# A change to a kernel

A Trainium2 kernel in raw Bass. Each change is traced through the code before it is run; then its result is given, and at the end why.

## The inputs

From the reference program:

~~~python
D_MODEL = 1024
BATCH = 1
SEQ = 256
DEPTH = 1
EPS = 1e-6
NEG = -1e30
A_HEADS = 8
A_KV_HEADS = 2
A_HEAD_DIM = 64
WINDOW = 128
BLOCK = 128
N_BUCKETS = 32
MAX_DISTANCE = 128
B_HEADS = 8
Q_LORA = 384
KV_LORA = 256
NOPE_DIM = 64
ROPE_DIM = 32
V_DIM = 64
ROPE_THETA = 10000.0
A_WIDTH = A_HEADS * A_HEAD_DIM
B_WIDTH = B_HEADS * V_DIM
MIX_WIDTH = A_WIDTH + B_WIDTH
IN_SPLITS = (A_WIDTH, A_KV_HEADS * A_HEAD_DIM, A_KV_HEADS * A_HEAD_DIM, Q_LORA, KV_LORA, ROPE_DIM)
IN_WIDTH = sum(IN_SPLITS)
N_EXPERTS = 16
EXPERT_FF = 1024
CAPACITY_FACTOR = 2
DEPTH_2 = 2
N_MIXERS = 2
S5_GROUP = 16
S5_GROUPS = D_MODEL // S5_GROUP
S5_STATE = 64
S5_CHUNK = 128
DT_MIN = 1e-3
DT_MAX = 1e-1
FOX_HEADS = 16
FOX_HEAD_DIM = D_MODEL // FOX_HEADS
Q_BLOCK = 128
FGATE_B_LO = 2.0
FGATE_B_HI = 6.0
D_FF = 2816
CONV_W = 3
N_S5 = (DEPTH_2 + 1) // 2
N_FOX = DEPTH_2 // 2
_drawn_inputs = setup_inputs
def setup_inputs(seed=0):
    out = dict(first_inputs(seed))
    for name, value in second_inputs(seed + 1).items():
        if name != "x":
            out[name + "_2"] = value
    return out
def setup_inputs(seed=0):
    import zlib
    import numpy as np
    out = dict(_drawn_inputs(seed))
    spreads = {}
    factors = {'a_sink': 8.0,
     'norm_g_2': 8.0,
     'ada_b_2': 5.599,
     's5_lam_re_2': 64.0,
     's5_lam_im_2': 64.0,
     's5_log_dt_2': 64.0,
     's5_b_re_2': 64.0,
     's5_b_im_2': 64.0,
     's5_c_re_2': 64.0,
     's5_c_im_2': 64.0,
     'ffn_conv_b_2': 8.0,
     'final_g_2': 32.78}
    for name, (base, spread) in spreads.items():
        noise = np.random.default_rng([zlib.crc32(name.encode()), seed]).standard_normal(out[name].shape)
        drawn = base * np.exp(spread * noise) if base else spread * noise
        out[name] = __import__('jax').numpy.asarray(drawn.astype(out[name].dtype))
    for name, factor in factors.items():
        out[name] = (out[name] * factor).astype(out[name].dtype)
    return out
~~~

## The kernel

This version passes the check below. Parts that the changes do not touch are left out, as marked.

~~~python
from contextlib import ExitStack
import concourse.bass as bass
import numpy as np
from concourse import mybir
F32 = mybir.dt.float32
I32 = mybir.dt.int32
F32R = mybir.dt.float32r
ALU = mybir.AluOpType
ACT = mybir.ActivationFunctionType
AX = mybir.AxisListType
ds = bass.ds
P = 128
D = 1024
T = 256
# ... lines 15 to 38 left out
SL = 4
# ... lines 40 to 59 left out
CONST = {"ident": (0, 128), "anti": (128, 128), "mask": (256, 256), "sel4": (512, 32), "sel1": (544, 1),
         "slot": (545, 128), "rope": (673, 64), "onehot": (737, LINE), "inv13": (737 + LINE, 13),
         "inv24": (750 + LINE, 24), "half2": (774 + LINE, 2), "mask2": (776 + LINE, 2), "mask8": (778 + LINE, 8),
         "mask16": (786 + LINE, 16), "sel64": (802 + LINE, 64), "all": (0, 866 + LINE)}
def constants():
# ... lines 65 to 69 left out
    part("ident")[p, p] = 1
# ... lines 71 to 74 left out
    part("slot")[:] = (p % 32)[None, :]
# ... lines 76 to 91 left out
    part("mask8")[p, p // 16] = 1
    part("mask16")[p, p % 16] = 1
    part("sel64")[p, p % 64] = 1
    part("inv24")[:] = np.float32([1 / NOPE] * 8 + [1 / ROPE] * 8 + [1 / NOPE] * 8)
    return k
def weight_plan():
    order, slot_of, nth, before, high_slot = [], {}, {}, {}, {}
    uses, holds, at = [0] * SLOTS, [None] * SLOTS, 0
    def load(name, n=1, times=1, apart=False, to=None):
        nonlocal at
        at = at if to is None else to
        first = sum(k[0] == name for k in order)
        for i in range(first, first + n):
            order.append((name, i))
            slot_of[name, i], nth[name, i], before[name, i] = at, uses[at], [holds[at]]
            holds[at] = (name, i)
            uses[at] += times
            at = (at + 1) % SLOTS
            if apart:
                high_slot[name, i] = at
                before[name, i].append(holds[at])
                holds[at] = (name, i)
                at = (at + 1) % SLOTS
    for first in (4, 2, 0):
        load("w_in", 1, apart=True, to=first)
    uses[1::2] = [1] * 3
    load("qkvb", 2, to=4)
# ... lines 119 to 127 stand in the diff
    load("ada", 2, to=2)
    load("expert", 4, NE, to=0)
    uses[slot_of["expert", SLOTS - 1]] -= 1
    load("s5", 2, apart=True, to=4)
    load("ada", 8, to=2)
    load("s5", 1, apart=True, to=4)
    load("ada", 2, to=0)
    load("s5", 1, apart=True, to=2)
    load("ada", 2, to=0)
    load("s5", 1, apart=True, to=0)
    load("s5", 1, apart=True, to=4)
    load("up0", 2, NF // 2, to=2)
    load("down0", 2, NF // 2, to=0)
    load("fox", 1, apart=True, to=4)
    load("fox", 1, apart=True, to=2)
    for first in (0, 4, 2, 0):
        load("fox", 1, apart=True, to=first)
    load("fox", 1, apart=True, to=4)
    load("fox", 1, apart=True, to=2)
    load("up1", 2, NF // 2, to=0)
    load("down1", 2, NF // 2, to=4)
    return order, slot_of, nth, before, high_slot
def released(name, i):
    if name == "w_in":
        return "z_mm", 2 * (i + 1)
    if name == "ada":
        return "ada_mm", i + 1
# ... lines 155 to 169 left out
def build(nc, x, cons, cols, rows, relb, wrt, wff, bf16z, w_in, w_qb, w_kvb, w_o, w_gate, w_up, w_down, ada_w,
          s5_in, s5_glu, s5_out, braw, craw, fox_in, fox_out, up0, dn0, up1, dn1, final_g, out):
    order, slot_of, nth_of, before, high_slot = weight_plan()
    line_dram = nc.dram_tensor("bias_line", [AH, BANK], F32).ap()
    gate_dram = nc.dram_tensor("forget_sums", [FH, T], F32).ap()
    with ExitStack() as ctx:
# ... lines 176 to 178 left out
        def S(name):
            if name not in sems:
                sems[name] = ctx.enter_context(nc.semaphore(name))
            return sems[name]
        ps = ctx.enter_context(nc.psum_tensor("ps", [P, 8, BANK], F32))
# ... lines 184 to 193 left out
        kc = sb("kc", [P, CONST["all"][1]])
# ... lines 195 to 220 left out
        def K(name, rows_=P):
            a, n = CONST[name]
            return kc[0:rows_, a:a + n]
# ... lines 224 to 233 left out
        ident = K("ident")
# ... lines 235 to 319 left out
        to = Bt_[:, 0:1024].rearrange("p (s k q j) -> p s k q j", s=2, k=2, q=4)
# ... lines 321 to 336 left out
        fg = kc[:, CONST["mask"][0]:CONST["mask"][0] + D]
# ... lines 338 to 394 left out
        filled_sem = [S(f"slot{i}_filled") for i in range(SLOTS)]
        N_PARAMS = 6
        IDENT = CONST["ident"][1]
# ... lines 398 to 405 left out
        class Chain:
            def __init__(self, eng, name):
                self.eng, self.sem, self.n, self.i, self.per, self.m = eng, S(name), 0, None, 0, 0
            def __call__(self, ins):
                ins.then_inc(self.sem, 1)
                if self.i is None:
# ... lines 412 to 416 left out
            def mark(self, ins):
                ins.then_inc(self.sem, 1)
                if self.i is None:
# ... lines 420 to 433 left out
        def _(sp):
# ... lines 435 to 442 left out
            def load(s, n, src):
                sp.dma_start(ring[:, s, 0:n], src).then_inc(filled_sem[s], 16)
# ... lines 445 to 447 left out
            def expert(e, j):
                load(slot_of["expert", j], SLOT, block(expert_src[j // 2], e * 2 + j % 2))
            def ffn_tiles(k, i, first):
                for b in range(2):
                    for name, n, src, parts in ((f"up{k}", 2048, (up0, up1)[k], ("up_low",)),
                                                (f"down{k}", 1024, (dn0, dn1)[k], ("down_low",))):
                        if first:
# ... lines 455 to 459 left out
                        load(s, n, src[ds(i * 2 + b, 1)].rearrange("a p n -> p (a n)"))
            for name, i in order:
# ... lines 462 to 467 left out
                elif name == "ada":
                    load(begin(name, i), SLOT, block(ada_w, i))
                elif name == "qkvb":
                    load(begin(name, i), (3 * 768, 2 * 1024)[i], (w_qb, w_kvb)[i])
                elif name == "w_o":
                    load(begin(name, i), SLOT, block(w_o, i))
# ... lines 474 to 482 left out
                            expert(1, j)
                        with sp.Fori(2, NE) as e:
                            for j in range(SLOTS):
                                sp.wait_ge(S("expert_mm"), e * SLOTS + (j + 1 - SLOTS))
                                expert(e, j)
                elif name == "s5":
                    load(begin(name, i), SLOT, block((s5_in, s5_glu, s5_out)[i // 2], i % 2))
                elif name == "up0" and i == 0:
                    ffn_tiles(0, 0, True)
                    with sp.Fori(1, NF // 2) as i2:
                        ffn_tiles(0, i2, False)
                elif name == "fox":
                    load(begin(name, i), SLOT, block(fox_in, i) if i < 6 else block(fox_out, i - 6))
                elif name == "up1" and i == 0:
                    ffn_tiles(1, 0, True)
                    with sp.Fori(1, NF // 2) as i2:
                        ffn_tiles(1, i2, False)
            for t in range(NT):
                sp.wait_ge(S("final"), t + 1)
                sp.dma_start(out[0, t * P:(t + 1) * P, :], XN[:, t, :]).then_inc(S("out_written"), 16)
            sp.wait_ge(S("out_written"), 16 * NT)
        @block.tensor
        def _(pe):
            def filled(name, i, more=0):
                s = slot_of[name, i]
                pe.wait_ge(filled_sem[s], filled_at(name, i, more))
# ... lines 509 to 514 stand in the diff
                    pe.wait_ge(S("xn_first1"), max(1, k))
                for c in range(NC):
                    if c == NC // 2:
                        pe.wait_ge(S("xn_normed"), k + 1)
                        if k != 1:
                            pe.wait_ge(S("xn_normed1"), max(1, k))
                    for t in range(NT):
                        last = pe.transpose(ps[:, c // 2, (c % 2) * T + t * P:(c % 2) * T + t * P + P],
                                            XN[:, t, c * P:c * P + P], ident)
                    if c % 2:
                        last.then_inc(S("xn_turned"), 1)
            def ht_ready(k):
                pe.wait_ge(S("ht_act"), k + 1)
                pe.wait_ge(S("ht_dve"), k + 1)
            def first_ready(k):
                pe.wait_ge(S("ht_act"), k + 1)
                pe.wait_ge(S("ht_low0"), SPLIT_TURNS.index(k) + 1)
            def second_ready(k):
                pe.wait_ge(S("ht_dve"), k + 1)
            def ada_product(n):
                m = n % STEPS
                w = filled("ada", n).rearrange("p (c n) -> p c n", c=NC)
                if n == 0:
                    pe.wait_ge(S("silu_c"), 1)
                elif m == 0:
                    pe.wait_ge(S("ada_copied"), n // STEPS)
                    pe.wait_ge(S("ada_kept"), n // STEPS)
                for c in range(NC):
                    j = c % 4
                    last = mm(ps[32 * j:32 * j + 32, 7, :], silz[:, c, STEPS - 1 - m:STEPS + 31 - m], w[:, c, :],
                              m == 0 and c < 4, m == STEPS - 1 and c >= 4, tile_position=(0, 32 * j))
                last.then_inc(S("ada_mm"), 1)
            def ada_turn(layer):
                pe.wait_ge(S("ada_copied"), layer + 1)
                for k in range(4):
                    last = mm(ps[:, 7, STEPS * k:STEPS * k + STEPS], adaS[:, layer % 2, k * P:k * P + P],
# ... lines 551 to 561 left out
            def rows_by_parts(name, i, lh, ll, banks, sem, turned=None, by_pairs=None):
                wh, wl = parts(name, i)
                quarters = [(t, c) for c in (0, 4) for t in range(NT)] if turned is not None else [(0, 0), (0, 4),
                                                                                                   (1, 0), (1, 4)]
                for n, (t, c0) in enumerate(quarters):
                    if c0 and not any(c for _, c in quarters[:n]):
                        part_ready(name, i, 1)
                        if turned is not None:
                            second_ready(turned)
                    for c in range(c0, c0 + 4):
                        if by_pairs and t == 0 and c % 2 == 0:
                            pe.wait_ge(S(by_pairs), c // 2 + 1)
                        for j, (l, w) in enumerate(((lh, wh), (ll, wh), (lh, wl))):
                            last = mm(ps[:, banks[t], :], l[:, c, t * P:t * P + P], w[:, c, :], c + j == 0,
# ... lines 576 to 578 left out
            def features(name, i, rh, rl, banks, sem, second_half=None, turned=None):
                wh, wl = parts(name, i)
                for n, (f, c0) in enumerate(((0, 0), (2, 0), (0, 4), (2, 4), (1, 0), (1, 4), (3, 0), (3, 4))):
                    if n == 2:
# ... lines 583 to 585 left out
                        if turned is not None:
                            second_ready(turned)
                    for c in range(c0, c0 + 4):
                        for j, (w, h) in enumerate(((wh, rh), (wl, rh), (wh, rl))):
                            last = mm(ps[:, banks[f // 2], (f % 2) * T:(f % 2) * T + T],
# ... lines 591 to 593 left out
            def gate_rows(layer, banks):
                for c in range(NC):
                    last = mm(ps[:, banks[c // 4], (c % 4) * P:(c % 4) * P + P],
                              mod[:, layer, 16 + c:17 + c].to_broadcast([P, P]), ident, True, True)
# ... lines 598 to 601 left out
            for n, (_, w) in enumerate(Z_COLS):
                wh, wl = (ringr[:, x_, 0:NC * w].rearrange("p (c n) -> p c n", c=NC)
                          for x_ in (high_slot["w_in", n], slot_of["w_in", n]))
                for t in range(NT):
                    for c in range(NC):
# ... lines 607 to 610 left out
                        for j, (l, w_) in enumerate(((XNr, wh), (hl, wh), (XNr, wl))):
                            last = mm(ps[:, 2 * n + t, 0:w], l[:, c, t * P:t * P + P], w_[:, c, 0:w], c + j == 0,
                                      c == 7 and j == 2)
                    last.then_inc(S("z_mm"), 1)
                if n == 0:
                    pe.wait_ge(S("params"), 16 * N_PARAMS)
                    mm(ps[0:AH, 6, 0:LINE], rb[:, :], K("onehot", BUCKETS + 1), True, True
                       ).then_inc(S("line_mm"), 1)
            ada_product(0)
# ... lines 620 to 622 left out
            for t in range(NT):
                for h in range(AH):
                    last = pe.transpose(ps[0:AD, 2 * t + h // 4, (h % 4) * P:(h % 4) * P + P],
                                        z[:, t, h * AD:h * AD + AD], ident)
                    if h % 4 == 3:
                        last.then_inc(S("qa_turned"), 1)
            for t in range(NT):
                for g in range(AKV):
                    last = pe.transpose(ps[0:AD, 4, (2 * t + g) * P:(2 * t + g) * P + P],
                                        z[:, t, Z_K + g * AD:Z_K + g * AD + AD], ident)
            last.then_inc(S("qa_turned"), 1)
            pe.wait_ge(S("zc_normed"), 1)
            for j in range(5):
                if j == 4:
                    pe.wait_ge(S("qa_copied"), 1)
                    pe.wait_ge(S("qk_split"), 1)
                for t in range(NT):
                    o = (j % 2) * T + t * P
                    last = pe.transpose(ps[:, (5, 6, 0)[j // 2], o:o + P], z[:, t, Z_CQ + j * P:Z_CQ + j * P + P],
                                        ident)
                if j in (1, 3, 4):
                    last.then_inc(S("c_turned"), 1)
            ada_product(1)
            pe.wait_ge(S("c_copied"), 5)
            pe.wait_ge(S("qa_copied"), 4)
            pe.wait_ge(S("qk_split"), 4)
            wq = filled("qkvb", 0)[:, 0:3 * 768].rearrange("p (c n) -> p c n", c=3)
            for t in range(NT):
                for n in range(2):
                    for c in range(3):
                        last = mm(ps[:, 2 * t + n, 0:384], cT[:, c, t * P:t * P + P],
                                  wq[:, c, 384 * n:384 * n + 384], c == 0, c == 2)
                    last.then_inc(S("qkv_mm"), 1)
            wk = filled("qkvb", 1)[:, 0:2 * 1024].rearrange("p (c n) -> p c n", c=2)
            pe.wait_ge(S("qk_split"), 5)
            for t in range(NT):
                for n in range(2):
                    if t == 1 and n == 1:
                        pe.wait_ge(S("qkv_copied"), 1)
                    for c in range(2):
                        last = mm(ps[:, (4, 5, 6, 0)[2 * t + n], :], cT[:, 3 + c, t * P:t * P + P],
                                  wk[:, c, BANK * n:BANK * n + BANK], c == 0, c == 1)
# ... lines 665 to 670 stand in the diff
                if g == 4:
                    ada_product(3)
                    ada_product(4)
                    pe.wait_ge(S("kb_normed"), 1)
                if g == 7:
                    pe.wait_ge(S("qb_copied"), 1)
                t = g // 2 % 2
                for h in range(4 * (g % 2), 4 * (g % 2) + 4):
                    src = qb[:, t, h * BQ:h * BQ + BQ] if g < 4 else kB[:, t, h, :]
                    last = pe.transpose(ps[0:BQ, g % 7, (h % 4) * P:(h % 4) * P + P], src, ident)
                last.then_inc(S("qb_turned" if g < 4 else "kb_turned"), 1)
            def scores(s):
                u, t, half, n = half_unit(s)
                for h in range(4 * (s % 2), 4 * (s % 2) + 4):
                    o = score(h, n)
                    if u < 2:
                        mm(o, qTa[:, h, t * P:t * P + P], kTa[:, h // 4, :], True, False)
                        mm(o, qTa[0:AD, h, t * P:t * P + P], kTl[0:AD, h // 4, :], False, False)
                        for L in (Lh, Ll):
                            last = mm(o, antiR, L[:, h, P * (1 - t):P * (1 - t) + T], False, L is Ll)
                    elif u < 4:
                        last = mm(o, qTb[0:BQ, h, t * P:t * P + P], kTb[0:BQ, h, :], True, True)
                    else:
                        f, r = (8 * half + h) // 2, h % 2
                        last = mm(o, fqT[64 * r:64 * r + 64, f, t * P:t * P + P],
                                  fkT[64 * r:64 * r + 64, f, 0:n], True, True)
                last.then_inc(S("scores_mm"), 1)
            def turn_probs(g):
# ... lines 699 to 702 left out
                for h in range(2):
                    for kb in range(n // P):
                        o = (2 * h + kb) * P
                        last = pe.transpose(ps[:, 4 + g % 2, o:o + P],
                                            Pex[:, 2 * (g % 4) + h, kb * P:kb * P + P], ident)
                last.then_inc(S("pt_turned"), 1)
            def outputs(g):
                u, t, half, n = half_unit(g // 2)
                pe.wait_ge(S("pt_copied"), g + 1)
                if g % 4 == 0 and u:
                    pe.wait_ge(S("o_copied"), u)
                pt = PT if u < 4 else PT2
                for hh in range(2):
                    h = 2 * (g % 4) + hh
                    for kb in range(n // P):
                        if u < 2:
                            v = z[:, kb, Z_V + AD * (h // 4):Z_V + AD * (h // 4) + AD]
                        elif u < 4:
                            v = kv[:, kb, P * h + NOPE:P * h + P]
                        else:
                            a = 512 * half + 64 * h
                            v = fv[:, kb, a:a + 64]
                        o = (2 * hh + kb) * P
                        last = mm(ps[:, 6, 64 * h:64 * h + 64], pt[:, g % 2, o:o + P], v, kb == 0,
                                  kb == n // P - 1)
                last.then_inc(S("pv_mm"), 1)
# ... lines 729 to 734 stand in the diff
                    if s < first + 6:
                        scores(s + 2)
                    between(s)
# ... lines 738 to 749 stand in the diff
            ada_product(7)
            first_ready(1)
            for i in range(2):
                rows_by_parts("w_o", i, XNr, wol, ((4, 5), (6, 0))[i], "wo_mm", turned=None if i else 1)
# ... lines 754 to 759 stand in the diff
                    last = mm(ps[:, 4, t * NE:t * NE + NE], HT[:, c, t * P:t * P + P], wr[:, c, :], c == 0, c == 7)
            last.then_inc(S("logits_mm"), 1)
            ada_product(10)
            pe.wait_ge(S("aff_ready"), 1)
            for t in range(NT):
                last = pe.transpose(ps[0:NE, 5, t * P:t * P + P], aff[:, t, :], ident)
# ... lines 766 to 776 stand in the diff
            def gather(half):
                for c in range(NC):
                    for t in range(NT):
                        for part in (xgh, xgl):
                            last = mm(ps[:, 4 + c // 2, (c % 2) * T:(c % 2) * T + T],
                                      part[:, t * D + c * P:t * D + c * P + P], GallR[:, t, half * T:half * T + T],
                                      t == 0 and part is xgh, t == 1 and part is xgl)
                    last.then_inc(S("xe_mm"), 1)
            gather(0)
            def expert(i, b):
                def at(per, add):
                    return i * (2 * per) + (b * per + add)
                zero = type(i) is int and i + b == 0
                def grouped(j, lhs, bank, first):
                    if j < SLOTS - 1:
                        w = filled("expert", j, i * 2 + b)
                    elif zero:
                        pe.wait_ge(S("extra_filled"), 16)
                        w = E_[:, :]
                    else:
                        w = filled("expert", j, i * 2 + (b - 1))
                    w = w.rearrange("p (c n) -> p c n", c=4)
                    for n in range(2):
                        for c in range(4):
                            last = mm(ps[32 * c:32 * c + 32, bank + n, :], lhs[:, c, :],
                                      w[:, c, BANK * n:BANK * n + BANK], first, not first,
                                      tile_position=(0, 32 * c))
                    last.then_inc(S("expert_mm"), 1)
                if type(i) is not int:
# ... lines 806 to 811 stand in the diff
                    grouped(j, rows[:, 4 * (j % 2):4 * (j % 2) + 4, :], 2 * (j // 2), j % 2 == 0)
                if type(i) is int and b:
                    pe.wait_ge(S("xe_copied"), 2 * NC)
                pe.wait_ge(S("gw_ready"), at(1, 1))
                for t in range(NT):
                    last = pe.transpose(ps[:, 7, t * P:t * P + P], Gw[:, t, :], ident)
                last.then_inc(S("sct_mm"), 1)
                for s_, (src, sem) in enumerate(((Gs, "g_copied"), (Us, "u_copied"))):
                    pe.wait_ge(S(sem), at(1, 1))
                    for f in range(NC):
# ... lines 822 to 827 stand in the diff
                pe.wait_ge(S("sct_copied"), at(1, 1))
                if b:
                    pe.wait_ge(S("table_ready"), i + 1)
                    for k in range(2):
                        for n in range(SL):
                            o = (k * SL + n) * S5P
                            last = mm(ps[:, 7, o:o + S5P], Bx[:, k, n, :], K("sel64"), True, True)
                    for q in range(4):
                        for k in range(2):
                            last = mm(ps[32 * q:32 * q + 32, 4, 0:SL * S5C], Bx[:, k, 0, 32 * q:32 * q + 32],
                                      OW[:, q, k, 0:SL, :].rearrange("p n c -> p (n c)"), k == 0, k == 1,
                                      tile_position=(0, 32 * q))
                    last.then_inc(S("table_mm"), 1)
                pe.wait_ge(S("y0_copied"), at(1, 1))
                pe.wait_ge(S("y1_copied"), at(1, 1))
                for n in range(2):
                    for t in range(NT):
                        mm(ps[:, 2 * n + t, :], ScT[:, t * P:t * P + P], Ys[:, BANK * n:BANK * n + BANK],
                           True, True).then_inc(S("scatter_mm"), 1)
                if b:
                    pe.wait_ge(S("bt_copied"), i + 1)
                    pe.wait_ge(S("kc_copied"), i + 1)
            expert(0, 0)
            gather(1)
            expert(0, 1)
# ... lines 853 to 859 stand in the diff
            pe.wait_ge(S("u_copied5"), 4)
            def bu(ct):
                pe.wait_ge(S("st_ready"), 2 * ct + 1)
                if ct:
                    pe.wait_ge(S("rot_in"), ct)
                for k in range(2):
                    for n in range(SL):
                        for q in range(4):
                            r = slice(32 * q, 32 * q + 32)
                            last = mm(ps[:, q, k * TJ:k * TJ + TJ], Bst[r, ct % 2, k, n, :],
                                      uP[r, ct, SL - 1 - n, :], n == 0, n == SL - 1, tile_position=(32 * q, 0))
                last.then_inc(S("bu_mm"), 1)
            def near(ct):
                pe.wait_ge(S("near_ready"), 2 * ct + 2)
                if ct >= 2:
                    pe.wait_ge(S("y_copied"), ct - 1)
                for n in range(SL):
                    w = (SL - n) * TJ
                    mm(ps[:, 4 + ct % 2, n * TJ:T], Kx[:, ct % 2, n, :], uT[:, ct, 0:w], n == 0, False)
            def far(ct):
                pe.wait_ge(S("st_ready"), 2 * ct + 2)
                pe.wait_ge(S("rot_out"), ct + 1)
                for n in range(SL):
                    for k in range(2):
                        for q in range(4):
                            last = mm(ps[32 * q:32 * q + 32, 4 + ct % 2, n * TJ:n * TJ + TJ],
                                      Cst[:, ct % 2, q, k * SL + n, :], xst[:, ct % 2, q, k, 0:TJ], False, k == 1,
                                      tile_position=(0, 32 * q))
                last.then_inc(S("cy_mm"), 1)
            def ada_step(k):
                if k and k % STEPS == 0:
                    ada_turn((ADA_FIRST + k) // STEPS - 1)
                if k < ADA_STEPS - ADA_FIRST:
                    ada_product(ADA_FIRST + k)
            bu(0)
            for ct in range(NC):
                near(ct)
                for k in ADA_AT[ct][0]:
                    ada_step(k)
                if ct + 1 < NC:
                    bu(ct + 1)
                for k in ADA_AT[ct][1]:
                    ada_step(k)
                if ct == NC - 1:
                    pe.wait_ge(S("mod_ready"), 1)
                    pe.wait_ge(S("ada_kept"), LAYERS)
                    gate_rows(0, (6, 7))
                far(ct)
            pe.wait_ge(S("y_low"), 1)
            for i in range(2):
                features("s5", 2 + i, XNr, yl, (2 * i, 2 * i + 1), "glu_mm", None if i else "y_low")
            pe.wait_ge(S("gate_copied"), 1)
            for i in range(2):
# ... lines 913 to 919 stand in the diff
                    pe.wait_ge(S("up_low"), i * 2 + (NF * k + b + 1))
                    for a in range(2):
                        for c in range(NC):
                            if first and a == 0 and c == NC // 2:
                                second_ready(turned)
                            for j, (w, h) in enumerate(((uh, HTh), (ul, HTh), (uh, HTl))):
                                last = mm(ps[:, b, a * T:a * T + T], w[:, b, a, c * P:c * P + P], h[:, c, :],
                                          c + j == 0, c == NC - 1 and j == 2)
                    last.then_inc(S("up_mm"), 1)
                def down(i, b, closing=False):
                    pe.wait_ge(S("down_low"), i * 2 + (NF * k + b + 1))
                    pe.wait_ge(S("g_ready"), i * 2 + (NF * k + b + 1))
                    for n in range(2):
                        for t in range(NT):
                            for g, w in ((gh, dh), (gl, dh), (gh, dl)):
                                last = mm(ps[:, 4 + 2 * n + t, :], g[:, b, t * P:t * P + P],
                                          w[:, b, BANK * n:BANK * n + BANK], False, False)
                            if closing and n + t < 2:
                                closed(4 + 2 * n + t)
                    last.then_inc(S("down_mm"), 1)
                    if closing:
                        closed(7)
                def closed(b):
                    mm(ps[:, b, :], zb[0:1, 0:P], zb[0:1, :], False, True).then_inc(S("ffn_mm"), 1)
                first_ready(turned)
                up(0, 0, True)
                gate_rows(2 * k + 1, (2, 3))
                with pe.Fori(0, NF // 2 - 1) as i:
                    up(i, 1)
                    down(i, 0)
                    up(i + 1, 0)
# ... lines 951 to 959 stand in the diff
            for i in range(2):
                features("fox", 2 + i, XNr, foxl, (4 + 2 * i, 5 + 2 * i), "fox_mm")
            pe.wait_ge(S("fk_copied"), 1)
            for c in range(NC):
                last = mm(ps[0:FH, 4, 0:T], wf[:, c, :], HT[:, c, :], c == 0, c == NC - 1)
            last.then_inc(S("f_mm"), 1)
            pe.wait_ge(S("fq_copied"), 4)
            rows_by_parts("fox", 4, XNr, foxl, (0, 1), "fox_mm")
            pe.wait_ge(S("F_parts"), 2)
            pe.wait_ge(S("fk_copied"), 4)
            for t in range(NT):
                last = pe.transpose(ps[:, 5, t * FH:t * FH + FH], ft[0:FH, 0, t * P:t * P + P],
                                    K("ident")[0:FH, 0:FH])
            last.then_inc(S("f_mm"), 1)
            gate_rows(2, (6, 7))
            rows_by_parts("fox", 5, XNr, foxl, (2, 3), "fox_mm")
            pe.wait_ge(S("fv_copied"), 4)
            pe.wait_ge(S("gate_copied"), 3)
            def turn_heads(r):
                pe.wait_ge(S("o_copied"), 5 + r)
                if r == 1:
                    pe.wait_ge(S("o_high"), 1)
                for c in range(4):
                    last = pe.transpose(ps[:, O_BANKS[r], c * P:c * P + P],
                                        XN[:, r // 2, (4 * (r % 2) + c) * P:(4 * (r % 2) + c) * P + P], ident)
                last.then_inc(S("o_turned"), 1)
            def project(n, t, bank, r):
                pe.wait_ge(S("w_low"), 2 * (12 + n) + 2)
                pe.wait_ge(S("o_low"), 2 * t + r + 1)
                wh, wl = (ringr[:, s, :].rearrange("p (c n) -> p c n", c=NC)
                          for s in (high_slot["fox", 6 + n], slot_of["fox", 6 + n]))
                for c in range(4 * r, 4 * r + 4):
                    for j, (l, w) in enumerate(((oh, wh), (foxl, wh), (oh, wl))):
                        last = mm(ps[:, bank, :], l[:, c, t * P:t * P + P], w[:, c, :], c + j == 0,
                                  c == NC - 1 and j == 2)
# ... lines 995 to 1000 stand in the diff
                    pe.wait_ge(S("o_high"), 2)
                if s >= 14:
                    project(0, 0, 7, s - 14)
                if s == 15:
                    turn_heads(2)
            attention(8, out_between)
            project(1, 0, 2, 0)
            turn_heads(3)
            project(1, 0, 2, 1)
            for r in range(2):
                for n in range(2):
                    project(n, 1, 4 + n, r)
            ffn(1, 6)
        @block.scalar
        def _(act):
            own = Chain(act, "act_own")
            act.dma_start(kc[:, 0:IDENT], cons[:, 0:IDENT]).then_inc(S("ident_loaded"), 16)
            act.dma_start(pc[:, :], cols).then_inc(S("cols_loaded"), 16)
            act.dma_start(kc[:, IDENT:], cons[:, IDENT:]).then_inc(S("params"), 16)
            act.dma_start(pr[:, :], rows.partition_broadcast(P)).then_inc(S("params"), 16)
            act.dma_start(rb[:, :], relb).then_inc(S("params"), 16)
            act.dma_start(wr[:, :, :], wrt).then_inc(S("params"), 16)
            act.dma_start(wf[:, :, :], wff).then_inc(S("params"), 16)
            act.dma_start(zb[:, :], bf16z).then_inc(S("params"), 16)
            def root(k, before, value, scaled=True):
                own(act.activation(warm[:, :], ident[:, 0:1], ACT.Sqrt))
# ... lines 1027 to 1050 left out
            def ada_copy(layer):
                act.wait_ge(S("ada_mm"), STEPS * (layer + 1))
                act.activation(adaS[:, layer % 2, :], ps[:, 7, :], ACT.Copy).then_inc(S("ada_copied"), 1)
            def ada_keep(layer):
                act.wait_ge(S("ada_turned"), layer + 1)
                act.activation(modraw[:, layer, :].rearrange("p (m k) -> p k m", k=4),
                               ps[:, 7, 0:4 * STEPS].rearrange("p (k m) -> p k m", k=4), ACT.Copy
                               ).then_inc(S("ada_kept"), 1)
# ... lines 1059 to 1109 left out
                act.activation(cT[:, j, :], ps[:, (5, 6, 0)[j // 2], (j % 2) * T:(j % 2) * T + T], ACT.Copy,
                               scale=C("cq", j) if j < 3 else C("ckv", j - 3)).then_inc(S("c_copied"), 1)
            for g in range(8):
                if g == 6:
                    act.wait_ge(S("qkv_var"), 1)
                    act.activation(rs24[:, :, 0:16], ss24[:, :, 0:16], ACT.Sqrt).then_inc(S("qkv_std"), 1)
                act.wait_ge(S("qkv_mm"), g + 1)
                t, n = g // 2 % 2, g % 2
                if g < 4:
                    act.activation(qb[:, t, 384 * n:384 * n + 384], ps[:, g, 0:384],
                                   ACT.Copy).then_inc(S("qkv_copied"), 1)
                else:
                    act.activation(kv[:, t, BANK * n:BANK * n + BANK], ps[:, (4, 5, 6, 0)[g - 4], :],
                                   ACT.Copy).then_inc(S("qkv_copied"), 1)
            act.wait_ge(S("line_spread"), 16)
            act.activation(Lh[:, :, :], Lb[:, :, :], ACT.Copy)
            act.activation(antiR, K("anti"), ACT.Copy)
            act.wait_ge(S("qkv_var"), 2)
            act.activation(rs24[:, :, 16:24], ss24[:, :, 16:24], ACT.Sqrt).then_inc(S("qkv_std"), 1)
            for g in range(4):
                act.wait_ge(S("qb_turned"), g + 1)
                t, h = g // 2, 4 * (g % 2)
                act.activation(qTb[0:BQ, h:h + 4, t * P:t * P + P],
                               ps[0:BQ, g, :].rearrange("p (h t) -> p h t", h=4), ACT.Copy,
                               scale=C("qbg")[0:BQ]).then_inc(S("qb_copied"), 1)
            act.wait_ge(S("qkv_mm"), 8)
            for s in range(8):
# ... lines 1137 to 1145 stand in the diff
            act.activation(rs13[:, 0, 0:4], ss13[:, 0, 0:4], ACT.Sqrt).then_inc(S("qkv_std"), 1)
            act.dma_start(craw_[:, :], craw).then_inc(S("c_loaded"), 16)
            features_in(1, lambda c: C("outg", c), None, (XNr, wol))
            act.wait_ge(S("s5_mul"), 1)
            act.activation(tk[:, 5, :], tk[:, 3, :], ACT.Sin).then_inc(S("s5a"), 1)
            act.activation(tk[:, 6, :], tk[:, 4, :], ACT.Sin).then_inc(S("s5a"), 1)
            root(1, "x_added", 4)
            features_in(2, lambda c: C("ln2", c), None)
            act.wait_ge(S("xn_turned"), 12)
            act.activation(xgh, XNf, ACT.Copy).then_inc(S("rows_high"), 1)
            act.wait_ge(S("logit_max"), 1)
            for t in range(NT):
                last = act.activation(lg[:, t, :], ps[:, 4, t * NE:t * NE + NE], ACT.Exp, bias=rmx[:, 1, t:t + 1],
                                      accum_out=rmx[:, 2, t:t + 1])
                last.then_inc(S("logit_exp"), 1)
            ada_copy(1)
            ada_keep(1)
            act.wait_ge(S("ada_kept"), ADA_FIRST // STEPS)
            act.dma_start(adaS[:, :, :].rearrange("p k n -> p (k n)"), braw).then_inc(S("b_loaded"), 16)
            def gathered(half):
                for c in range(NC):
                    act.wait_ge(S("xe_mm"), half * NC + (c | 1) + 1)
                    act.activation(xeA[:, c, half * T:half * T + T], ps[:, 4 + c // 2, (c % 2) * T:(c % 2) * T + T],
                                   ACT.Copy, scale=C("ln2", c)).then_inc(S("xe_copied"), 1)
            gathered(0)
            def expert(i, b):
                def at(per, add):
                    return i * (2 * per) + (b * per + add)
                if type(i) is not int:
# ... lines 1175 to 1254 left out
            act.activation(GBs.rearrange("p (b n) -> p b n", b=2), ps[:, 6:8, :], ACT.Copy
                           ).then_inc(S("gate_copied"), 1)
# ... lines 1257 to 1261 left out
            def ffn(k, turned, layer, roots):
                def up_high(i, b, first=False):
                    name = f"up{k}"
                    act.wait_ge(filled_sem[slot_of[name, b]], filled_at(name, b, i))
                    if not first:
# ... lines 1267 to 1269 left out
                def down_high(i, b, first=False):
                    name = f"down{k}"
                    act.wait_ge(filled_sem[slot_of[name, b]], filled_at(name, b, i))
                    if not first:
# ... lines 1274 to 1283 left out
                act.activation(GB.rearrange("p (b n) -> p b n", b=2), ps[:, 2:4, :], ACT.Copy
                               ).then_inc(S("gate_copied"), 1)
                def tiles(i, ups, first=False, ahead=None):
                    for b in range(2):
# ... lines 1288 to 1293 left out
                        if b == 0:
                            down_high(i, 1, first)
                            if ahead is not None:
# ... lines 1297 to 1324 left out
            for j in range(4):
# ... lines 1326 to 1329 left out
                if j == 1:
                    act.wait_ge(S("gate_mm"), 3)
                    act.activation(GBx.rearrange("p (b n) -> p b n", b=2), ps[:, 6:8, :], ACT.Copy
                                   ).then_inc(S("gate_copied"), 1)
                    apart_high(act, 13)
                    own(act.activation(warm[:, :], ident[:, 0:1], ACT.Exp))
# ... lines 1336 to 1462 left out
        def _(v):
# ... lines 1464 to 1478 left out
            def features_in(k, scale, bias, split=None, amid=None):
                for c in range(4, 8):
                    v.wait_ge(S("xn_turned"), 4 * k + c // 2 + 1)
                    src = ps[:, c // 2, (c % 2) * T:(c % 2) * T + T]
                    if scale is None:
                        last = v.tensor_copy(HT[:, c, :], src)
                    elif bias is None:
# ... lines 1486 to 1668 left out
            def attention(first, between):
                maxima(first)
                maxima(first + 1)
                for s in range(first, first + 8):
                    probs_copied(2 * s)
                    probs_copied(2 * s + 1)
                    if s < first + 6:
# ... lines 1676 to 1780 left out
            for _r in range(CAP // 8):
# ... lines 1782 to 1789 left out
            for t in range(NT):
                last = tt(GallR[:, t, :].rearrange("p (e s) -> p e s", s=CAP),
                          K("slot")[:, 0:CAP].unsqueeze(1).to_broadcast([P, NE, CAP]),
                          bcast(posT[:, t, :], [P, NE, CAP]), ALU.is_equal)
            last.then_inc(S("gall_ready"), 1)
            def modulation(kept, a, b):
                v.wait_ge(S("ada_kept"), kept)
# ... lines 1797 to 1802 left out
            def expert(i, b):
                def at(per, add):
                    return i * (2 * per) + (b * per + add)
                for t in range(NT):
                    last = ts(Gw[:, t, :], K("slot"), posT[:, t, ds(i * 2 + b, 1)], aff[:, t, ds(i * 2 + b, 1)],
# ... lines 1808 to 1815 left out
                if b:
                    v.wait_ge(S("table_mm"), i + 1)
                    kc = Kc_[:, ds(i * (SL * S5C), SL * S5C)]
                    stt(kc[:, 0:S5C], K("mask16"), pc[:, ds(i + COLS["s5d"][0], 1)], ps[:, 4, 0:S5C], ALU.mult,
                        ALU.add)
                    v.tensor_copy(kc[:, S5C:SL * S5C], ps[:, 4, S5C:SL * S5C]).then_inc(S("kc_copied"), 1)
# ... lines 1822 to 1866 left out
            for ct in range(NC):
# ... lines 1868 to 1876 left out
                for s, turn in enumerate(turns(ct)):
                    last = tt(to[:, s], g, turn, ALU.mult)
# ... lines 1879 to 1881 left out
                tt(xst[:, b, :, 0, 1:TJ + 1], to[:, 0, 0], to[:, 1, 1], ALU.subtract)
                tt(xst[:, b, :, 1, 1:TJ + 1], to[:, 0, 1], to[:, 1, 0], ALU.add).then_inc(S("rot_out"), 1)
# ... lines 1884 to 1906 left out
            v.wait_ge(S("gate_copied"), 1)
            add_gated(GBs, (4, 5, 6, 7), "s5out_mm", 0)
            def ffn(k, turned, layer, roots):
# ... lines 1910 to 1926 left out
                def tiles(i, ups, ahead=None):
                    for b in range(2):
# ... lines 1929 to 1943 left out
                        if b == 0:
                            down_low(i, 1)
                            if ahead is not None:
# ... lines 1947 to 1955 left out
                v.wait_ge(S("gate_copied"), layer + 1)
# ... lines 1957 to 2004 left out
            v.wait_ge(S("gate_copied"), 3)
# ... lines 2006 to 2073 left out
~~~

## The check

Each version is built for the chip and then run in the instruction-level simulator with its race detector on. The run must end, and the outputs must be finite and agree with the reference within bounds. A version can fail by a data race, a semaphore race, a deadlock, NaN or inf, wrong values, a read of memory that it has not written, or a refusal by the build. The simulator fills memory that was never written with NaN and refuses most reads of bytes that still belong to an earlier tile.

## Change 1, to the kernel above

~~~diff
--- before.py
+++ after.py
@@ -119,9 +119,10 @@
     load("ada", 2, to=2)
     load("ada", 2, to=0)
     load("ada", 1, to=2)
+    load("ada", 1, to=3)
     load("w_o", 1, apart=True, to=4)
     load("w_o", 1, apart=True, to=0)
-    for slot in (3, 2, 3, 2, 3):
+    for slot in (2, 3, 2, 3):
         load("ada", 1, to=slot)
     order.append(("extra", 0))
     load("expert", 2, NE, to=4)
@@ -509,6 +510,9 @@
                 return ring[:, s, :]
             def mm(o, l, r, a, z_, **kw):
                 return pe.matmul(o, l, r, start=a, stop=z_, skip_group_check=True, **kw)
+            def keep_busy(n, bank):
+                for _r in range(n):
+                    mm(ps[:, bank, 0:T], ident, kc[:, 0:T], True, True)
             def turn(k):
                 pe.wait_ge(S("xn_first"), k + 1)
                 if k != 1:
@@ -665,6 +669,7 @@
                     last.then_inc(S("qkv_mm"), 1)
             ada_product(2)
             pe.wait_ge(S("qkv_copied"), 8)
+            keep_busy(2, 6)
             for g in range(8):
                 if g == 0:
                     pe.wait_ge(S("qb_rotated"), 2)
@@ -729,6 +734,8 @@
             def attention(first, between):
                 scores(first)
                 scores(first + 1)
+                if first == 8:
+                    keep_busy(8, 7)
                 for s in range(first, first + 8):
                     turn_probs(2 * s)
                     turn_probs(2 * s + 1)
@@ -738,12 +745,18 @@
                     outputs(2 * s)
                     outputs(2 * s + 1)
             pe.wait_ge(S("qb_copied"), 4)
+            ada_product(5)
+            keep_busy(3, 1)
             pe.wait_ge(S("kb_copied"), 4)
             def ada_between(s):
-                if s == 2:
-                    ada_product(5)
-                if s == 4:
+                if s == 1:
+                    pe.wait_ge(S("ada_copied"), 1)
+                    keep_busy(2, 7)
                     ada_turn(0)
+                if s == 3:
+                    pe.wait_ge(S("ada_kept"), 1)
+                if s in (3, 4, 6, 7):
+                    keep_busy(2, 7)
             attention(0, ada_between)
             ada_product(6)
             turn(1)
@@ -754,6 +767,7 @@
             for n in (8, 9):
                 ada_product(n)
             turn(2)
+            keep_busy(2, 6)
             ht_ready(2)
             for t in range(NT):
                 for c in range(NC):
@@ -766,11 +780,13 @@
             last.then_inc(S("logits_mm"), 1)
             ada_product(11)
             ada_turn(1)
+            keep_busy(2, 3)
             pe.wait_ge(S("pos_ready"), 1)
             for t in range(NT):
                 last = pe.transpose(ps[:, 6, t * NE:t * NE + NE], aft[0:NE, 5, t * P:t * P + P],
                                     K("ident")[0:NE, 0:NE])
             last.then_inc(S("logits_mm"), 1)
+            keep_busy(3, 3)
             pe.wait_ge(S("gall_ready"), 1)
             pe.wait_ge(S("rows_low"), 1)
             pe.wait_ge(S("ada_kept"), ADA_FIRST // STEPS)
@@ -806,6 +822,8 @@
                     pe.wait_ge(S("xe_ready"), i * 2 + (b - 1))
                 pe.wait_ge(S("x_added"), at(4, 4))
                 for j in range(4):
+                    if j == 3:
+                        keep_busy(5, 5)
                     if zero and j < 2:
                         pe.wait_ge(S("xe_copied"), 4 * j + 4)
                     rows = xeA[:, :, b * CAP:b * CAP + CAP] if type(i) is int else xe
@@ -822,6 +840,7 @@
                         last = mm(ps[:, 4, s_ * T + f * CAP:s_ * T + f * CAP + CAP], src[:, f * P:f * P + P],
                                   K("sel4"), True, True)
                 last.then_inc(S("sum_mm"), 1)
+                keep_busy(2, 6)
                 pe.wait_ge(S("act_ready"), at(1, 1))
                 for j in range(4, 6):
                     grouped(j, aT[:, 4 * (j % 2):4 * (j % 2) + 4, :], 5, j == 4)
@@ -853,7 +872,9 @@
             with pe.Fori(1, NE // 2) as i:
                 for b in range(2):
                     expert(i, b)
+            keep_busy(8, 5)
             turn(3)
+            keep_busy(4, 5)
             first_ready(3)
             for i in range(2):
                 features("s5", i, XNr, s5l, (4 + 2 * i, 5 + 2 * i), "u_mm", turned=None if i else 3)
@@ -913,7 +934,9 @@
                 rows_by_parts("s5", 4 + i, y2h, y2l, (4 + 2 * i, 5 + 2 * i), "s5out_mm",
                               by_pairs=None if i else "y2_ready")
             def ffn(k, turned):
+                keep_busy(8, 0)
                 turn(turned)
+                keep_busy(5, 4)
                 for b in range(4, 8):
                     mm(ps[:, b, :], zb[0:1, 0:P], zb[0:1, :], True, False)
                 def up(i, b, first=False):
@@ -951,9 +974,13 @@
                     down(i, 1)
                 up(NF // 2 - 1, 1)
                 down(NF // 2 - 1, 0)
+                pe.wait_ge(S("gate_copied"), 2 * k + 2)
+                keep_busy(7, 3)
                 down(NF // 2 - 1, 1, True)
             ffn(0, 4)
+            keep_busy(8, 3)
             turn(5)
+            keep_busy(4, 4)
             first_ready(5)
             for i in range(2):
                 features("fox", i, XNr, foxl, (2 * i, 2 * i + 1), "fox_mm", turned=None if i else 5)
@@ -995,6 +1022,8 @@
                 if r:
                     last.then_inc(S("foxout_mm"), 1)
             def out_between(s):
+                if s < 10:
+                    keep_busy(2, 7)
                 if s in (10, 12):
                     turn_heads(s // 2 - 5)
                 if s == 14:
@@ -1137,9 +1166,9 @@
                 exponentials(s)
                 if s < 4:
                     wo_high(s // 2, s % 2)
-                if s == 3:
+                if s == 0:
                     ada_copy(0)
-                if s == 5:
+                if s == 2:
                     ada_keep(0)
             own(act.activation(warm[:, :], ident[:, 0:1], ACT.Sqrt))
             act.wait_ge(S("qkv_var"), 3)
~~~

### Trace

1. Inventory of the hunks, in order.
   - `weight_plan`: the slot 3 `ada` load (index 5) moves ahead of both `w_o` loads; the later list becomes (2, 3, 2, 3).
   - `keep_busy(n, bank)`: n matmuls, `ident` by `kc[:, 0:T]`, into columns 0:256 of a bank, start and stop both set, with no wait and no increment.
   - Before the g loop: bank 6, twice.
   - Attention with `first == 8`: bank 7, 8 times.
   - `ada_product(5)` moves before attention, then bank 1; `ada_between` is rebuilt on bank 7 with `ada_copied` and `ada_kept`.
   - After `turn(2)`: bank 6. After `ada_turn(1)` and after the pos transposes: bank 3.
   - Expert: bank 5 at `j == 3`; bank 6 after `sum_mm`.
   - Around `turn(3)`: bank 5. In `ffn`: banks 0, 4 and 3. Around `turn(5)`: banks 3 and 4. In `out_between`: bank 7 for s = 8, 9.
   - ACT: `ada_copy(0)` moves to s = 0, `ada_keep(0)` to s = 2.

2. Slots. Before: ada 0,1 in 2,3; 2,3 in 0,1; 4 in 2; 5..9 in 3,2,3,2,3. After: 5 in 3, then 6..9 in 2,3,2,3. The slots and per-slot order are identical; only the queue position of ada 5 differs. Its load needs ada 1 released, `ada_mm` >= 2, which product 1 gives before the qkv matmuls. `w_o` 0 comes after and needs the qkvb slots, so no cycle arises.

3. Operands. `kc[:, 0:256]` is ident plus anti; `fg` starts at column 256 and does not touch them. The PE waited for `params` at `n == 0` of the z matmuls, before the first `keep_busy`. Stationary is 128 columns, moving 256, output 1 KiB inside one bank: legal.

4. Do the new ACT positions deadlock? ACT at s = 0 waits `ada_mm` >= 6; product 5 is issued before `attention(0, ...)`. PE at s = 1 waits `ada_copied` >= 1, which ACT gives after `exponentials(0)` and `wo_high(0, 0)`. ACT at s = 2 waits `ada_turned` >= 1, given by PE in `between(1)`, which needs from ACT nothing past the probabilities of s = 1. PE at s = 3 waits `ada_kept` >= 1 from ACT s = 2, whose `wo_high(1, 0)` needs w_o 1, released at `ada_mm` >= 4. The chain advances.

5. Bank 7 in that attention. At s = 1 the fill follows `ada_copied` >= 1, so the sum is out. At s = 3, 4, 6, 7 it follows `ada_kept` >= 1, so the turned data is out. `ada_product(6)` starts with the start flag. Nothing is lost. Whether `adaS` shares bytes with an earlier buffer is in left-out lines.

6. Bank 6 before the g loop: its kv part (g = 6) is read by ACT, counted in `qkv_copied` >= 8. Bank 1: read as `qb_turned` group 1, covered by `qb_copied` >= 4. Both close.

7. Bank 6 after `turn(2)`: it held the w_o output for t = 0. `turn(2)` waits `xn_first`, `xn_first1`, `xn_normed` and `xn_normed1`, which follow the residual additions. Bank 3 after `ada_turn(1)`: last written by `turn(2)`, read into HT, covered by `ht_ready(2)`.

8. Expert, bank 5, expert(0, 0). `gather(0)` puts c = 2, 3 into bank 5 (`4 + c // 2`). At j = 1 the `zero` branch waits `xe_copied` >= 8, so at j = 3 ACT has read all of half 0. Safe here.

9. Expert(0, 1) is different. The order on PE is `expert(0, 0)`, `gather(1)`, `expert(0, 1)`. `gather(1)` writes bank 5 again; its reader is ACT, `act.activation(xeA[:, c, ...], ps[:, 4 + c // 2, ...])` for c = 2, 3, raising `xe_copied` to 11 and 12. Which wait does PE pass before the new write? `zero` is `i + b == 0`, false for b = 1, so the inner `xe_copied` wait is skipped. `type(i) is not int` is false, so no `xe_ready` wait. Left is `x_added` >= at(4, 4) = 8, which counts residual additions fed by expert(0, 0)'s scatter, issued before `gather(1)`.

10. Could the weight waits order it? j = 0, 1, 2 pass `filled`, a DMA count; the slots of expert 1 are reused on `expert_mm`, a PE semaphore. The rows read are `xeA[:, :, 32:64]`, part of half 0, so no half 1 copy is needed. The SP lines for expert 1 are partly left out, but nothing printed ties them to ACT's reads.

11. The covering wait exists: `if type(i) is int and b: pe.wait_ge(S("xe_copied"), 2 * NC)`. It stands after the `for j in range(4)` loop. The first four groups use only banks 0 to 3 (`2 * (j // 2)`), so it was early enough for the old code, whose next writes were bank 7, then 4, then 5. `keep_busy(5, 5)` at `j == 3` sits inside the loop, ahead of it. PE's write to bank 5 and ACT's reads of c = 2, 3 thus have no ordering edge. The Trainium skill's PSUM page says TensorE writing and ScalarE reading one bank and quadrant at once is a collision, unarbitrated, returning wrong reads. If the write lands earlier, half 1's rows are replaced too.

12. Later trips: in the dynamic loop bank 5 was freed by the preceding expert's `y0_copied` wait. For b = 1, table work uses banks 7 and 4. Bank 6 after `sum_mm` comes after `xe_copied` >= 16 for expert(0, 1). These hold.

13. Remaining fills. Bank 5 around `turn(3)` follows the y waits. Bank 3 in `ffn` follows `gate_copied` >= 2k + 2: 2 for k = 0, 4 for k = 1, matching the four gate copies in order. Bank 7 in `attention(8, ...)` follows `gate_copied` >= 3, and `project` into bank 7 begins at s = 14. Bank 4 after `turn(turned)` and `turn(5)` follows the norms of rows whose additions read that bank. Bank 0 at the head of `ffn` rests on `y2_ready` or on the heads' completion, whose producers are partly left out.

14. Weighing: no deadlock is found and the slots are unchanged. The earliest fault is the bank 5 fill in expert(0, 1), unordered against ACT's copies from `gather(1)`. A race detector should report it whatever the timing; wrong values would only be its consequence. The forecast is a data race.

Verdict before the run: it fails with a data race (chance of passing: 10 in 100).

### Result

The version failed with a data race.

~~~text
PsumBankConflict: PSUM bank conflict (core 0): PE WRITE(ps) and the earlier Activation READ(ps) both use PSUM bank 5, partitions 0-31, and nothing orders them: the earlier instruction is Activation instruction #142 and engine PE is only synchronized with Activation instructions through #138.
Prior Instruction I-4738 : ACT Activation wait:S[xe_mm]>=12 out=[dt.float32@XH_set+1792:[[4096, 128], [1, 256]]] in=[dt.float32@ps_set+2816:[[4096, 128], [1, 256]], 0, dt.float32@pc_set+11:[[450, 128], [1, 1]], 0] func=ActivationFunctionType.Copy  update:S[xe_copied]++1
Current Instruction I-1358 :  PE Matmult out=[dt.float32@ps_set+2560:[[4096, 128], [1, 256]]] in=[dt.float32@kc_set:[[1377, 128], [1, 256]], dt.float32@kc_set:[[1377, 128], [1, 128]]] start_tensor_calc=True stop_tensor_calc=True tile_size=(128, 128) tile_position=(0, 0) 
~~~

## Trying a fix

Steps 9 and 11 found it. The earlier access, Activation #142 with `xe_mm` >= 12, reads `ps_set+2816`: bank 5, c = 3, half 1. The current matmul is `keep_busy(5, 5)` in `expert(0, 1)`, with PE ordered only through #138. A wait for `xe_copied` >= 12 must precede that fill.

~~~diff
--- before.py
+++ after.py
@@ -824,4 +824,6 @@
                 for j in range(4):
                     if j == 3:
+                        if type(i) is int and b:
+                            pe.wait_ge(S("xe_copied"), NC + 4)
                         keep_busy(5, 5)
                     if zero and j < 2:
~~~

Half 0 gives 8 copies and half 1's c = 0 to 3 give four more, so 12 closes both reads of bank 5. The later wait for 16 still covers the other banks. A deadlock would need `gathered(1)` to depend on group 3 of `expert(0, 1)`; its printed waits name only `xe_mm`, though the ACT lines around its call are left out. The remaining risk is a hidden conflict in the later fills, mainly bank 0 in `ffn`, whose producers are partly unprinted. Chance of passing: 85 in 100.

The patched version passed the check.

The run confirms that the fill in `expert(0, 1)` is now ordered and that the added wait brings no deadlock; the patched version was not run on a chip. The patch cures the fault and keeps every fill. It gives up overlap: the fill and group j = 3 stay behind ACT's copies of c = 0 to 3. Moving the existing wait for `2 * NC` ahead of the fill would also serve, but holds PE for four more copies.

## Why change 1 failed

The rule that decides the case is in the message and on the skill's PSUM page: different engines must not use one bank and quadrant at once, even at different columns. Before the change the first four groups wrote only banks 0 to 3, and the wait for `2 * NC` copies after the j loop stood ahead of PE's next write to any bank that `gather(1)` had filled.

The skill page says such an overlap raises an error and corrupts ScalarE's reads. Nothing printed prevents it, so a run on a chip could go wrong; whether the two overlap in time there was not tried.

The trace in hindsight. The forecast was right, by the real cause. Steps 9 and 11 decided it, and both hold. The result settles step 10's doubt: no weight or SP wait carried the order. The patched version also settles, for the simulator only, the fills, all of which it keeps, and the moved `ada_copy` and `ada_keep`. The fill in `expert(0, 0)` passed unchanged, as step 8 expected from its `xe_copied` wait. Steps 5, 10, 12 and 13 leaned partly on left-out lines: the bytes of `adaS`, the SP expert loads, the readers behind `y0_copied`, and the producers before the bank 0 fill.

To carry over. When filler matmuls are added inside a loop shared by peeled and dynamic trips, check for each peeled trip that the wait freeing their PSUM bank is passed before the fill, and not merely later in the same body.
